# A change to a kernel

A Trainium2 kernel in Tile. Each change is traced through the code before it is run; then its result is given, and at the end why.

## The inputs

From the reference program:

~~~python
D_MODEL = 1024
BATCH = 1
SEQ = 1024
DEPTH = 2
DEC_BATCH = 8
DEC_SEQ = 8
PAST_LEN = 1024
PAGE_SIZE = 128
N_META = 16
EPS = 1e-6
MASK_NEG = -1e30
A_WIDTH = D_MODEL // 2
A_HEAD = 128
A_HEADS = A_WIDTH // A_HEAD
A_CHUNK = 64
B_WIDTH = D_MODEL // 2
CONV_W = 31
C_HEADS = 8
C_HEAD_DIM = 64
C_WIDTH = C_HEADS * C_HEAD_DIM
C_KV_HEADS = 2
C_KV_WIDTH = C_KV_HEADS * C_HEAD_DIM
IDX_HEADS = 4
IDX_DIM = 64
TOPK_MAX = 256
Q_BLOCK = 128
ROPE_THETA = 500000.0
ROT_DIM = C_HEAD_DIM // 4
IDX_SCALE = (IDX_HEADS * IDX_DIM) ** -0.5
IN_SIZES = (A_WIDTH, A_WIDTH, A_WIDTH, A_WIDTH, 2 * B_WIDTH, B_WIDTH, C_WIDTH, C_KV_WIDTH, C_KV_WIDTH, IDX_HEADS * IDX_DIM, IDX_DIM, IDX_HEADS, C_WIDTH, 3 * D_MODEL)
N_IN = sum(IN_SIZES)
F32 = jnp.float32
kernel_name = 'hybrid_hgrn2_conformer_dsa_step'
_drawn_inputs = setup_inputs
def setup_inputs(seed: int = 0) -> dict:
    key = jax.random.key(seed)
    ks = jax.random.split(key, 32)
    n_pages = PAST_LEN // PAGE_SIZE
    used = DEC_BATCH * n_pages
    n_phys = used + max(1, used // 4)
    nrm = jax.random.normal
    page_table = jax.random.permutation(ks[0], n_phys)[:used].reshape(DEC_BATCH, n_pages).astype(jnp.int32)
    return {
        'x_prompt': nrm(ks[1], (BATCH, SEQ, D_MODEL), F32),
        'x_sample': nrm(ks[2], (DEC_BATCH, DEC_SEQ, D_MODEL), F32),
        'cache_k': nrm(ks[3], (DEPTH, n_phys, PAGE_SIZE, C_KV_HEADS, C_HEAD_DIM), F32),
        'cache_v': nrm(ks[4], (DEPTH, n_phys, PAGE_SIZE, C_KV_HEADS, C_HEAD_DIM), F32),
        'cache_kidx': nrm(ks[5], (DEPTH, n_phys, PAGE_SIZE, IDX_DIM), F32),
        'state_hgrn': 0.5 * nrm(ks[6], (DEPTH, DEC_BATCH, A_HEADS, A_HEAD, A_HEAD), F32),
        'state_conv': 0.5 * nrm(ks[7], (DEPTH, DEC_BATCH, CONV_W - 1, B_WIDTH), F32),
        'page_table': page_table,
        'meta_tokens': nrm(ks[8], (N_META, D_MODEL), F32),
        'norm_g': 1.0 + 0.05 * nrm(ks[9], (DEPTH, D_MODEL), F32),
        'w_in': nrm(ks[10], (DEPTH, D_MODEL, N_IN), F32) * D_MODEL ** -0.5,
        'b_in': 0.01 * nrm(ks[11], (DEPTH, N_IN), F32),
        'lb_logits': 0.5 * nrm(ks[12], (DEPTH, A_WIDTH), F32),
        'hgrn_norm_g': 1.0 + 0.05 * nrm(ks[13], (DEPTH, A_HEAD), F32),
        'conv_w': nrm(ks[14], (DEPTH, CONV_W, B_WIDTH), F32) * CONV_W ** -0.5,
        'conv_b': 0.01 * nrm(ks[15], (DEPTH, B_WIDTH), F32),
        'conv_ln_g': 1.0 + 0.05 * nrm(ks[16], (DEPTH, B_WIDTH), F32),
        'conv_ln_b': 0.01 * nrm(ks[17], (DEPTH, B_WIDTH), F32),
        'conv_pw': nrm(ks[18], (DEPTH, B_WIDTH, B_WIDTH), F32) * B_WIDTH ** -0.5,
        'w_pa': nrm(ks[19], (DEPTH, A_WIDTH, D_MODEL), F32) * A_WIDTH ** -0.5,
        'w_pb': nrm(ks[20], (DEPTH, B_WIDTH, D_MODEL), F32) * B_WIDTH ** -0.5,
        'w_pc': nrm(ks[21], (DEPTH, C_WIDTH, D_MODEL), F32) * C_WIDTH ** -0.5,
        'w_out': nrm(ks[22], (DEPTH, D_MODEL, D_MODEL), F32) * D_MODEL ** -0.5,
        'final_norm_g': 1.0 + 0.05 * nrm(ks[23], (D_MODEL,), F32),
    }
def setup_inputs(seed=0):
    import zlib
    import numpy as np
    out = dict(_drawn_inputs(seed))
    spreads = {}
    factors = {'b_in': 2.905,
     'conv_b': 8.0,
     'conv_ln_g': 3.577,
     'conv_ln_b': 22.724,
     'hgrn_norm_g': 2.991}
    for name, (base, spread) in spreads.items():
        noise = np.random.default_rng([zlib.crc32(name.encode()), seed]).standard_normal(out[name].shape)
        drawn = base * np.exp(spread * noise) if base else spread * noise
        out[name] = __import__('jax').numpy.asarray(drawn.astype(out[name].dtype))
    for name, factor in factors.items():
        out[name] = (out[name] * factor).astype(out[name].dtype)
    return out
~~~

## The kernel

This version passes the check below. Parts that the changes do not touch are left out, as marked.

~~~python
import numpy as np
import concourse.bass as bass
import concourse.tile as tile
import concourse.bacc as bacc
from concourse import mybir
import itertools
from contextlib import ExitStack
import concourse._compat as _compat
def _quiet(msg, *args, **kwargs):
    pass
_compat.warn_once_per_call_stack = _quiet
F32 = mybir.dt.float32
F32R = mybir.dt.float32r
BF16 = mybir.dt.bfloat16
I32 = mybir.dt.int32
U8 = mybir.dt.uint8
AF = mybir.ActivationFunctionType
OP = mybir.AluOpType
AX = mybir.AxisListType
PSUM = bass.MemoryType.PSUM
DRAM = bass.MemoryType.DRAM
DEPTH, D, NP, NS, NT = 2, 1024, 1040, 64, 1104
NIN = 8260
O_AQ, O_AF, O_AI, O_AZ, O_GA, O_GG, O_BZ = 0, 512, 1024, 1536, 2048, 2560, 3072
O_C, O_CZ, O_GATE = 3584, 4676, 5188
NTS = [(0, 384), (384, 384), (768, 336)]
TROWS = [128] * 8 + [80]
NEG = -1e30
EPS = 1e-6
CGROUPS = [(O_C + 512, 290), (O_C + 802, 290)]
BLK = {"af": 0, "aq": 4, "az": 8, "ga": 12, "gg": 16, "bz": 20, "v": 24, "q": 28, "cz": 32, "gate": 36, "pw": 60, "pa": 62,
       "pb": 66, "pc": 70, "out": 74}
BCOL = {"aq": 0, "af": 4, "v": 8, "az": 12, "ga": 16, "gg": 20, "bz": 24, "cz": 28, "gate": 32, "q": 217}
NVEC = 93 + 124 + 4
MASK = -2.0 ** 100
FILL = {"n0": 14, "cp": 0, "mw": 0, "ic": 20, "ik": (4, 4, 4), "iq": 2, "is": (4, 4, 4, 4, 4, 4), "iw": 4, "ib": 4, "ir": 4, "in": 24, "ig": 4, "na": (16, 16, 16), "nb": (16, 16, 16),
# ... lines 37 to 39 left out
SIDE = {"t0": (5000, 10000, 10000, 10000, 10000, 10000), "tr": (4200, 4200, 4200, 4200, 4200, 4200, 4200, 2000, 0), "tk": 4200, "ti": (1400, 2800, 2800, 2800, 2800, 2800), "ts": 3000, "na": 4000, "nb": 4000, "nc": 4000,
        "hd": 3000, "hl": (2500, 2500, 2500, 2500, 3000, 5000, 8000), "hs": 1000, "hk": 2000, "ho": 2000, "ht": 2000, "he": 8000,
        "c0": 8000, "cc": 1200, "c1": 6000}
KSEL = 4
DBG = 0
KEEP = 30
ORD = {mybir.EngineType.PE}
CPK = 16
_CONST = {}
def _layout():
    rope_theta, rot, half = 500000.0, 16, 8
    pos = np.concatenate([np.arange(NP), 1024 + np.tile(np.arange(8), 8)]).astype(np.float32)
    inv = (np.float64(rope_theta) ** (-np.arange(half, dtype=np.float64) * 2.0 / rot)).astype(np.float32)
    ang = (pos[:, None] * inv[None]).astype(np.float32).astype(np.float64)
    c, s = np.cos(ang), np.sin(ang)
    rc = np.zeros((9 * 128, 16))
    rs = np.zeros((9 * 128, 16))
    rc[:NT] = np.concatenate([c, c], 1)
    rs[:NT] = np.concatenate([-s, s], 1)
    rc = rc.reshape(9, 128, 16).transpose(1, 0, 2).reshape(128, 144)
    rs = rs.reshape(9, 128, 16).transpose(1, 0, 2).reshape(128, 144)
    rope = np.stack([np.tile(c.T, (16, 1)), np.concatenate([np.tile(-s.T, (8, 1)), np.tile(s.T, (8, 1))], 0)])
# ... lines 62 to 65 left out
    caus = np.where(i[None] <= i[:, None], 0.0, NEG)
    z["caus"] = caus
    lv = []
# ... lines 69 to 71 left out
    up = [[t for t in range(128) if t % (2 * m) >= m] for m in (1, 2, 4, 8, 16)]
    z["lv"] = np.stack([v[:, u] for v, u in zip(lv, up)], 1).astype(np.float64).reshape(128, 320)
    lv8 = np.zeros((128, 4, 80))
# ... lines 75 to 79 left out
    same = (r[:, None] < 16) & (r[None] <= r[:, None])
    seq = (r[:, None] >= 16) & (r[None] >= 16) & ((r[:, None] - 16) // 8 == (r[None] - 16) // 8) & (r[None] <= r[:, None])
    cm80 = np.zeros((128, 80))
    cm80[:80] = np.where(same | seq, 0.0, NEG)
    z["cm80"] = cm80
    selw = np.zeros((128, 3, 128))
    cols = np.zeros((128, 3, 80))
    hsel = np.zeros((128, 3, 4))
# ... lines 88 to 104 left out
    selm = np.zeros((128, 5, 128))
# ... lines 106 to 115 left out
    z["selm"] = selm.reshape(128, 640)
    bd = np.zeros((128, 8))
    for t in range(16, 80):
        bd[t, (t - 16) // 8] = 1
    z["bd"] = bd
    z["p16"] = np.stack([i % 16, i % 16 + 1280], 1)
    off, o = {}, 0
    order = ("rc", "rs", "cm80", "selw", "cols", "hsel", "bd", "p16", "ident", "lv", "lv8", "selm", "caus")
    for k in order:
        off[k] = (o, z[k].shape[1])
        o += z[k].shape[1]
    return np.concatenate([z[k] for k in order], 1).astype(np.float32), off, rope.astype(np.float32)
CONST, COFF, ROPE = _layout()
NCONST = CONST.shape[1]
SCOFF = {}
# ... lines 131 to 134 left out
SCN = _o
def trunk(tc, a, o, depth=DEPTH):
    nc = tc.nc
    V, S, G, T, Y = nc.vector, nc.scalar, nc.gpsimd, nc.tensor, nc.sync
    es = ExitStack()
    def f(x):
        return x.bitcast(F32)
    cst = es.enter_context(tc.tile_pool(name="cst", bufs=1))
    dram = es.enter_context(tc.tile_pool(name="dram", bufs=1, space=DRAM))
    big = es.enter_context(tc.tile_pool(name="big", bufs=1))
    wst = es.enter_context(tc.tile_pool(name="wst", bufs=2))
    sm = es.enter_context(tc.tile_pool(name="sm", bufs=4))
    spl = es.enter_context(tc.tile_pool(name="spl", bufs=2))
    pmm = es.enter_context(tc.tile_pool(name="pmm", bufs=2, space=PSUM))
    ptp = es.enter_context(tc.tile_pool(name="ptp", bufs=3, space=PSUM))
    pac = es.enter_context(tc.tile_pool(name="pac", bufs=1, space=PSUM))
    plg = es.enter_context(ExitStack())
    pair = []
    def banks(n):
        plg.close()
        pair[:] = [plg.enter_context(tc.tile_pool(name="plg", bufs=n, space=PSUM))]
    banks(1)
    def mmt():
        return pmm.tile([128, 512], F32, name="mm", tag="mm")
    turn = itertools.count()
    def dmt():
        return mmt() if next(turn) % 5 < 2 else tpt()
    def lgt():
        return pair[0].tile([128, 1024], F32, name="lg", tag="lg")
    def tpt():
        return ptp.tile([128, 512], F32, name="tp", tag="tp")
    def spt():
        return spl.tile([128, NT], F32, name="sp", tag="sp")
    def wtile(nm, dt=F32R):
        return wst.tile([128, 8, 128], dt, name=nm, tag=nm)
    def act_(out, in_, fn, **kw):
        S.activation(out, in_, fn, **kw)
    XH = big.tile([128, 8, NT], F32R, name="xh", tag="xh")
    XL = big.tile([128, 8, NT], F32R, name="xl", tag="xl")
    def dtile(nm, shape):
        return dram.tile(shape, F32, name=nm, tag=nm)
# ... lines 176 to 184 left out
    def cload(names, nm, eng):
        off = COFF[names[0]][0]
        w = COFF[names[-1]][0] + COFF[names[-1]][1] - off
        t = cst.tile([128, w], F32, name=nm, tag=nm)
        eng.dma_start(t, a["const"][:, off:off + w])
        return {n: t[:, COFF[n][0] - off:COFF[n][0] - off + COFF[n][1]] for n in names}
    ones = cst.tile([128, 128], F32, name="ones", tag="ones")
    V.memset(ones, 1.0)
    eps = cst.tile([128, 1], F32, name="eps", tag="eps")
    V.memset(eps, EPS)
    vec = cst.tile([128, depth, NVEC], F32, name="vec", tag="vec")
    S.dma_start(vec, a["vec"])
    pvs = [(vec[:, l], vec[:, l, 93:217].rearrange("p (j c) -> p j c", c=4)) for l in range(depth)]
    lbs = [None]
    def lower_bounds():
        for l in range(1, depth):
            pv = pvs[0][0]
            l0, l1 = pv[:, 77:81], pv[:, 81:85]
            w = cst.tile([128, 6, 4], F32, name="lbw", tag="lbw")
# ... lines 204 to 215 left out
    def weights(l, blk, eng=None):
        wr, wh, wl = wtile("wr", F32), wtile("wh"), wtile("wl")
        Y.dma_start(wr, a["wp"][l, blk])
        S.copy(wh, wr)
        (eng or G).tensor_tensor(wl, wr, f(wh), op=OP.subtract)
        return wh, wl
    def wchunk(l, blk, eng=None):
        wh, wl = weights(l, blk, eng)
        return lambda k: wh[:, k, :], lambda k: wl[:, k, :]
    def wpair(l, blk):
        wh, wl = weights(l, blk)
        return [(lambda k, j=j: wh[:, 2 * k + j, :], lambda k, j=j: wl[:, 2 * k + j, :]) for j in range(2)]
    def dense1(w, K, xh, xl, nn, slot=None):
        wh, wl = w
        ps = (slot or mmt)()
        for k in range(K):
            T.matmul(ps[:, 0:nn], wh(k), xh(k), start=(k == 0), stop=False)
            T.matmul(ps[:, 0:nn], wh(k), xl(k), start=False, stop=False)
            T.matmul(ps[:, 0:nn], wl(k), xh(k), start=False, stop=(k == K - 1))
        return ps[:, 0:nn]
    def cols_of(t, n0, nn, k0=0):
        return lambda k: t[:, k0 + k, n0:n0 + nn]
    def stream(l, pv, chunks, slot):
        parts = [(c, g) for c in (0, 1) for g in (0, 1)] + [(0, 2), (1, 2)]
        parts += [(c, g) for c in range(2, len(chunks)) for g in range(3)]
        ws, bufs = {}, {}
        def get(i):
            if i < len(chunks) and i not in ws:
                nm, c = chunks[i]
                ws[i] = wchunk(l, BLK[nm] + c, V if i == 2 else G)
        get(0)
        for i, g in parts:
            get(i + 1)
            nm, c = chunks[i]
            bcol = BCOL[nm]
            wh, wl = ws[i]
            if g == 0:
                bufs[i] = spt()
            n0, nn = NTS[g]
            ps = slot[0]()[:, 0:nn]
            sl = slice(n0, n0 + nn)
            for k in range(8):
                T.matmul(ps, wh(k), XH[:, k, sl], start=(k == 0), stop=False)
                T.matmul(ps, wh(k), XL[:, k, sl], start=False, stop=False)
                T.matmul(ps, wl(k), XH[:, k, sl], start=False, stop=(k == 7))
                if k == 7:
                    act_(bufs[i][:, sl], ps, AF.Identity, bias=pv[:, bcol + c:bcol + c + 1])
                    if g == 2:
                        S.dma_start(fD[nm][c], bufs[i])
                yield True
    class Side:
        def __init__(self, gen):
            self.gen, self.debt, self.n = gen, 0, 0
        def __call__(self, key, j=0):
            ns = SIDE[key] if isinstance(key, str) else key
            self.debt += ns[j] if isinstance(ns, tuple) else ns
            while self.debt > 0:
                n = next(self.gen, None)
                if n is None:
                    break
                self.debt -= n
                self.n += 1
            if DBG: HOOK((key, j) if isinstance(key, str) else ("flush", 0), 1)
        def flush(self):
            self(10 ** 9)
    def alternate(*gens):
        gens = list(gens)
        while gens:
            for g in list(gens):
                n = next(g, None)
                if n is None:
                    gens.remove(g)
                else:
                    yield n
    class Filler:
        def __init__(self, gen):
            self.gen, self.steps, self.last = gen, 0, 24 * 60
        def __call__(self, key, j=0):
            n = FILL[key] if isinstance(key, str) else key
            n = n[j] if isinstance(n, tuple) else n
            for _ in range(min(n, self.last - self.steps)):
                if next(self.gen, None) is None:
                    break
                self.steps += 1
            if DBG: HOOK((key, j) if isinstance(key, str) else ("upto", 0))
        def upto(self, chunk):
            self(24 * chunk - self.steps)
    def inv_rms(ps, nn, tmp):
        r = tmp.tile([128, 384], F32, name="rr", tag="rr", bufs=1)
        act_(r[:, 0:nn], ps, AF.Sqrt, scale=1.0 / D, bias=eps[:, 0:1])
        V.reciprocal(r[:, 0:nn], r[:, 0:nn])
        return r
    def norm_group(H, pv, g, r, tmp):
        n0, nn = NTS[g]
        sl = slice(n0, n0 + nn)
        for k in range(8):
            t = tmp.tile([128, 384], F32, name="xn", tag="xn")
            V.scalar_tensor_tensor(t[:, 0:nn], H[:, k, sl], pv[:, 56 + k:57 + k], r[:, 0:nn], op0=OP.mult, op1=OP.mult)
            S.copy(XH[:, k, sl], t[:, 0:nn])
            (G if k % 2 else V).tensor_tensor(XL[:, k, sl], t[:, 0:nn], f(XH[:, k, sl]), op=OP.subtract)
    st0 = ExitStack()
    hpool = st0.enter_context(tc.tile_pool(name="hp", bufs=1))
    tmp0 = st0.enter_context(tc.tile_pool(name="ntmp", bufs=2))
    H0 = hpool.tile([128, 8, NT], F32, name="hT", tag="hT")
    for g, (n0, nn) in enumerate(NTS):
        for kh in range(2):
            Y.dma_start(H0[:, 4 * kh:4 * kh + 4, n0:n0 + nn], a["x"][4 * kh:4 * kh + 4, :, n0:n0 + nn].rearrange("k p n -> p k n"))
        ps = mmt()
        for k in range(8):
            sq = tmp0.tile([128, 384], F32, name="sq", tag="sq")
            if k % 2:
                V.tensor_tensor(sq[:, 0:nn], H0[:, k, n0:n0 + nn], H0[:, k, n0:n0 + nn], op=OP.mult)
            else:
                act_(sq[:, 0:nn], H0[:, k, n0:n0 + nn], AF.Square)
            T.matmul(ps[:, 0:nn], ones, sq[:, 0:nn], start=(k == 0), stop=(k == 7))
        norm_group(H0, pvs[0][0], g, inv_rms(ps[:, 0:nn], nn, tmp0), tmp0)
    cb = cload(("rc", "rs", "cm80", "selw", "cols", "hsel", "bd", "p16"), "cb", S)
    rc, rs = (cb[n].rearrange("p (t d) -> p t d", t=9) for n in ("rc", "rs"))
    selw, cols, hsel = (cb[n].rearrange("p (g m) -> p g m", g=3) for n in ("selw", "cols", "hsel"))
    cm80, bdm, p16 = cb["cm80"], cb["bd"], cb["p16"]
    ident = cload(("ident",), "ident", S)["ident"]
    lvu = cst.tile([128, 5, 64], U8, name="lvu", tag="lvu")
    lv8u = cst.tile([128, 4, 80], U8, name="lv8u", tag="lv8u")
    selm = cst.tile([128, 5, 128], BF16, name="selm", tag="selm")
    caus = cst.tile([128, 128], BF16, name="caus", tag="caus")
    for nm, dst in (("lv", lvu.rearrange("p g m -> p (g m)")), ("lv8", lv8u.rearrange("p g m -> p (g m)")),
                    ("selm", selm.rearrange("p g m -> p (g m)")), ("caus", caus)):
        off, w = COFF[nm]
        t = spt()
        S.dma_start(t[:, 0:w], a["const"][:, off:off + w])
        V.tensor_copy(dst, t[:, 0:w])
    ptr = cst.tile([128, 8], I32, name="ptr", tag="ptr")
    S.dma_start(ptr, a["ptr"])
    rowid = cst.tile([128, depth, 8], I32, name="rowid", tag="rowid")
    for l in range(depth):
        V.tensor_scalar(rowid[:, l], ptr, 16.0, p16[:, l:l + 1], op0=OP.mult, op1=OP.add)
    def layer(l, hst, late):
        pv, cw = pvs[l]
        chunks = [(nm, c) for c in range(4) for nm in ("gg", "ga")]
        chunks += [(nm, h) for h in range(4) for nm in ("v", "af", "aq", "az")]
        chunks += [(nm, c) for nm, n in (("bz", 4), ("q", 4), ("cz", 4), ("gate", 24)) for c in range(n)]
        slot = [dmt]
        fill = Filler(stream(l, pv, chunks, slot))
        fill("n0")
        for _ in late:
            pass
        hst.close()
        cvs, ctr, scs, tks, mbs, dve = (ExitStack() for _ in range(6))
        cvp = cvs.enter_context(tc.tile_pool(name="cv1", bufs=1, side="right"))
        fill.upto(2)
        dve.enter_context(tc.manual_schedule(engines={mybir.EngineType.DVE}))
        taps = Side(conv(l, pv, cw, cvp))
        for c in range(3, 9):
            taps("t0", c - 3)
            fill.upto(c)
        slot[0] = mmt
        ctp = ctr.enter_context(tc.tile_pool(name="ctr", bufs=1, side="right"))
        CTr = ctp.tile([128, 9, 580], F32, name="CTr", tag="CTr")
        fill("cp")
        cproj(l, CTr, taps)
        scp = scs.enter_context(tc.tile_pool(name="scp", bufs=1))
        SC = scp.tile([128, SCN], F32, name="SC", tag="SC")
        SC8 = scp.tile([128, NT], F32, name="SC8", tag="SC8")
# ... lines 379 to 381 left out
        tk1 = tks.enter_context(tc.tile_pool(name="tk1", bufs=1))
# ... lines 383 to 390 left out
        pwp = tks.enter_context(tc.tile_pool(name="pwp", bufs=1))
        with tc.tile_pool(name="hg1", bufs=1, side="right") as h1:
# ... lines 393 to 399 left out
        mbp = mbs.enter_context(tc.tile_pool(name="mbp", bufs=1, side="right"))
        MB = mbp.tile([128, SCN], BF16, name="MB", tag="MB")
        MB8 = mbp.tile([128, NT], BF16, name="MB8", tag="MB8")
        with tc.tile_pool(name="tk2", bufs=1) as tk2:
# ... lines 404 to 411 left out
        fill.last = 24 * 60 - KEEP
# ... lines 413 to 418 left out
    def cproj(l, CTr, taps):
        with tc.tile_pool(name="cpk", bufs=CPK, side="right") as cpk, tc.tile_pool(name="cpr", bufs=2, side="right") as cpr, \
                tc.tile_pool(name="cpt", bufs=2, side="right") as cpt:
            for gi, (c0, w) in enumerate(CGROUPS):
                brep = cpr.tile([128, 290], F32, name="brep", tag="brep")
                Y.dma_start(brep[:, 0:w], a["b_in"][l, c0:c0 + w].partition_broadcast(128))
                ch, cl = [], []
                for k2 in range(4):
                    cr = cpr.tile([128, 2, 290], F32, name="cr", tag="cr")
                    Y.dma_start(cr[:, :, 0:w], a["wc"][l, gi, k2])
                    for k in range(2):
                        h_ = cpk.tile([128, 290], F32R, name="ch", tag="ch")
                        l_ = cpk.tile([128, 290], F32R, name="cl", tag="cl")
# ... lines 432 to 452 left out
    def rope_q():
        qv = fD["q"].rearrange("c (k f) n -> c k f n", k=2)
        rv = [rD[64 * h:64 * h + 64].rearrange("(c k e) n -> c k e n", c=4, k=2) for h in range(2)]
        with tc.tile_pool(name="rq", bufs=1) as rq:
            R, X, C, N = (rq.tile([128, NT], F32, name=nm, tag=nm) for nm in ("R", "X", "C", "N"))
# ... lines 458 to 470 left out
    def rope(x, nh, t, rows, tmp, parts):
        cb = rc[0:rows, t, :].unsqueeze(1).to_broadcast([rows, nh, 16])
        sb = rs[0:rows, t, :].unsqueeze(1).to_broadcast([rows, nh, 16])
        A = tmp.tile([128, 9, 16], F32, name="rA", tag="rA", bufs=1)
        B = tmp.tile([128, 9, 16], F32, name="rB", tag="rB", bufs=1)
        V.tensor_tensor(A[0:rows, 0:nh], x[:, :, 0:16], cb, op=OP.mult)
        V.tensor_tensor(B[0:rows, 0:nh, 0:8], x[:, :, 8:16], sb[:, :, 0:8], op=OP.mult)
        V.tensor_tensor(B[0:rows, 0:nh, 8:16], x[:, :, 0:8], sb[:, :, 8:16], op=OP.mult)
        for h0, h1 in parts:
            V.tensor_tensor(x[:, h0:h1, 0:16], A[0:rows, h0:h1], B[0:rows, h0:h1], op=OP.add)
    def indexer(l, CTr, SC, SC8, fill, taps):
        with tc.tile_pool(name="ixc", bufs=1) as xc, tc.tile_pool(name="ixt", bufs=2) as xt:
            KIH = xc.tile([128, NT], F32R, name="KIH", tag="KIH")
            KIL = xc.tile([128, NT], F32R, name="KIL", tag="KIL")
            ki8 = xc.tile([64, 80], F32, name="ki8", tag="ki8")
            kk = xt.tile([128, 1152], F32, name="rl", tag="rl").rearrange("p (t c) -> p t c", t=9)
# ... lines 487 to 502 left out
            wsc = xc.tile([128, 9, 4], F32, name="wsc", tag="wsc")
# ... lines 504 to 506 left out
            def qstack(t, rows):
# ... lines 508 to 511 left out
                q = xt.tile([128, 2, 2, 128], F32R, name="qs", tag="qs")
# ... lines 513 to 518 left out
                return q, lo, hi
            def qk(dst, q, h, rows, c0, c1):
                j, e = divmod(h, 2)
                T.matmul(dst, q[:, j, e, 0:rows], KIH[:, c0:c1], start=True, stop=False)
                T.matmul(dst, q[64 * e:64 * e + 64, j, e, 0:rows], KIL[64 * e:64 * e + 64, c0:c1], start=False, stop=True)
            ws = xc.tile([128, 3, 80], F32, name="ws", tag="ws")
# ... lines 525 to 529 left out
            for g in range(3):
                m = 128 if g < 2 else 64
                w4 = sm.tile([128, 4], F32, name="w4", tag="w4")
                w1 = sm.tile([128, 1], F32, name="w1", tag="w1")
# ... lines 534 to 537 left out
            for i in range(7, 1, -1):
# ... lines 539 to 541 left out
                for h in range(4):
# ... lines 543 to 549 left out
                    rl = xt.tile([128, 1152], F32, name="rl", tag="rl")
# ... lines 551 to 559 left out
            qs8 = xc.tile([64, 8, 4, 8], F32, name="qs8", tag="qs8")
            qt8 = xc.tile([128, 4, 16], F32R, name="qt8", tag="qt8")
# ... lines 562 to 568 left out
            CH = ((0, 512), (512, 1024), (1024, NT))
            def gather(g, r):
                m = 128 if g < 2 else 64
                pg, pc = lgt(), pac.tile([128, 512], F32, name="ac", tag="ac")
                for (c0, c1), dst in zip(CH, (pg[0:80, 0:512], pg[0:80, 512:1024], pc[0:80, 0:80])):
                    T.matmul(dst, ws[0:m, g, :], r[0:m, c0:c1], start=True, stop=True)
                if g == 0:
                    S.copy(SC8[0:80, 0:1024], pg[0:80])
                    V.tensor_tensor(SC8[0:80, 1024:NT], pc[0:80, 0:80], cm80[0:80], op=OP.add)
                else:
                    V.tensor_tensor(SC8[0:80, 0:1024], SC8[0:80, 0:1024], pg[0:80], op=OP.add)
                    V.tensor_tensor(SC8[0:80, 1024:NT], SC8[0:80, 1024:NT], pc[0:80, 0:80], op=OP.add)
            fill("iw")
            kraw = sample_kidx(l, 0, xt)
            for g in range(2):
# ... lines 584 to 596 left out
                r = xt.tile([128, 1152], F32, name="rl", tag="rl")
# ... lines 598 to 608 left out
            r = xt.tile([128, 1152], F32, name="rl", tag="rl")
# ... lines 610 to 613 left out
            fill("in")
    def gather_rows(dst, cache, l, bb):
        src = cache.rearrange("l n (g s) h d -> (l n g) (s h d)", s=8) if len(cache.shape) == 5 else \
            cache.rearrange("l n (g s) d -> (l n g) (s d)", s=8)
        G.indirect_dma_start(out=dst, out_offset=None, in_=src,
                             in_offset=bass.IndirectOffsetOnAxis(ap=rowid[:, l, bb:bb + 1], axis=0))
    def sample_kidx(l, bb, xt):
        raw = xt.tile([128, 8, 64], F32, name="kir", tag="kir")
        gather_rows(raw.rearrange("p s d -> p (s d)"), a["cache_kidx"], l, bb)
        ps = tpt()
        for j in range(4):
            T.transpose(ps[:, 128 * j:128 * j + 128], raw[:, 2 * j:2 * j + 2, :].rearrange("p j d -> p (j d)"), ident)
        def keys():
            ki = xt.tile([64, 1024], F32, name="kib", tag="kib", bufs=1)
            kv = ki.rearrange("p (n j e) -> p e j n", j=4, e=2)
            S.copy(kv[:, 0], ps[0:64].rearrange("p (j n) -> p j n", j=4))
            S.copy(kv[:, 1], ps[64:128].rearrange("p (j n) -> p j n", j=4))
            return ki
        return keys
    def segments(SC, SC8):
        return [(SC8[0:80], NT, 80)] + [(SC[:, SCOFF[i]:SCOFF[i] + 128 * (i + 1)], 128 * (i + 1), 128) for i in range(2, 8)]
    def topk(SC, SC8, t1):
        F = t1.tile([128, 7], I32, name="F", tag="F")
        segs = segments(SC, SC8)
        def steps(j0, j1):
            M = t1.tile([128, 7], I32, name="M", tag=f"M{j0}")
            cnt = t1.tile([128, 7], F32, name="cnt", tag=f"cnt{j0}")
# ... lines 641 to 643 left out
            for bit in range(31, -1, -1):
                for j in range(j0, j1):
                    s, n, rows = segs[j]
                    jk = t1.tile([128, NT], BF16, name="jk", tag="jk")
# ... lines 648 to 655 left out
    def topk_masks(SC, SC8, MB, MB8, F, t1):
        v = F.bitcast(F32)
        cnt = t1.tile([128, 7], F32, name="cnt", tag="cnt")
        need = t1.tile([128, 7], F32, name="need", tag="need")
        mbs = [MB8[0:80]] + [MB[:, SCOFF[i]:SCOFF[i] + 128 * (i + 1)] for i in range(2, 8)]
        for j, (s, n, rows) in enumerate(segments(SC, SC8)):
            r = slice(0, rows)
            le = t1.tile([128, NT], BF16, name="le", tag="jk")
            eq = t1.tile([128, NT], BF16, name="eq", tag="eq")
            cs = t1.tile([128, NT], F32, name="cs", tag="cs")
# ... lines 666 to 676 left out
    def attention(l, MB, MB8, fill):
        with ExitStack() as st:
            ac = st.enter_context(tc.tile_pool(name="atc", bufs=1))
            at = st.enter_context(tc.tile_pool(name="att", bufs=2))
            prs = st.enter_context(ExitStack())
            pp = prs.enter_context(tc.tile_pool(name="atp", bufs=8))
            def ptile(nm="P"):
                return pp.tile([128, 1024], F32, name=nm, tag="P")
# ... lines 685 to 688 left out
            KD = [ac.tile([128, 1024], F32R, name=f"KD{k}", tag=f"KD{k}") for k in range(2)]
            KL = ac.tile([128, 1024], F32R, name="KL", tag="KL")
# ... lines 691 to 700 left out
            VS = [ac.tile([128, 8, 128], F32R, name=f"VS{k}", tag=f"VS{k}") for k in range(2)]
# ... lines 702 to 706 left out
            def queries(i):
                qr = at.tile([128, 4, 128], F32, name="qr", tag="qr")
                Y.dma_start(qr, fD["q"][:, :, 128 * i:128 * i + 128].rearrange("c p n -> p c n"))
                Q = at.tile([128, 2, 4, 128], F32R, name="Q", tag="Q")
                lo, hi = qr[0:64], qr[64:128]
                act_(Q[0:64, 0], lo, AF.Copy, scale=0.125)
                act_(Q[64:128, 1], hi, AF.Copy, scale=0.125)
                V.scalar_tensor_tensor(Q[64:128, 0], lo, 0.125, f(Q[0:64, 0]), op0=OP.mult, op1=OP.subtract)
                V.scalar_tensor_tensor(Q[0:64, 1], hi, 0.125, f(Q[64:128, 1]), op0=OP.mult, op1=OP.subtract)
                return Q
            banks(2)
            def scores(Q, i, k, c):
                n = 128 * (i + 1)
                p = ptile()
                nm = sm.tile([128, 4], F32, name="nm", tag="nm")
# ... lines 722 to 726 left out
                for j, (c0, c1) in enumerate(parts):
                    ps = pair[0].tile([128, 512], F32, name="sc", tag="sc")[:, 0:c1 - c0]
# ... lines 729 to 741 left out
            def values(P, i, k, oc):
                def turned(kt):
                    ps = tpt()
                    for c in range(4):
                        T.transpose(ps[:, 128 * c:128 * c + 128], P[c][:, 128 * kt:128 * kt + 128], ident)
                    ph = at.tile([128, 512], F32R, name="ph", tag="ph", bufs=3)
                    pl = at.tile([128, 512], F32R, name="pl", tag="pl", bufs=3)
                    S.copy(ph, ps)
                    V.tensor_tensor(pl, ps, f(ph), op=OP.subtract)
                    return ph, pl
                acc = pac.tile([128, 512], F32, name="ac", tag="ac")
# ... lines 753 to 771 left out
            Q = queries(7)
            fill("aq")
            for i in range(7, -1, -1):
                oc = at.tile([128, 4, 128], F32, name="oc", tag="oc")
                for k in range(2):
                    if k:
                        Qn = queries(i - 1) if i else None
                    P = []
# ... lines 780 to 790 left out
                Q = Qn
# ... lines 792 to 795 left out
            attend_tail(l, MB8, ac, at, prs.enter_context(tc.tile_pool(name="akv", bufs=2)), fill)
    def attend_tail(l, MB8, ac, at, akv, fill):
        qr = at.tile([128, 4, 128], F32, name="qr", tag="qr")[:, :, 0:80]
        Y.dma_start(qr, fD["q"][:, :, 1024:NT].rearrange("c p n -> p c n"))
        kv8 = at.tile([80, 256], F32, name="kv8", tag="kv8")
# ... lines 801 to 803 left out
        kT8 = at.tile([128, 80], F32, name="kT8", tag="kT8")
        S.copy(kT8, pk[:, 0:80])
        qb = at.tile([128, 8, 2, 4, 8], F32, name="qb", tag="Q")
        qt = at.tile([128, 2, 4, 16], F32, name="qt", tag="oc")
# ... lines 808 to 814 left out
        oc = at.tile([128, 4, 80], F32, name="oc8", tag="ph", bufs=3)
        kvv = kvD[0:8].rearrange("t p c -> p t c")
        def load(g):
            raw = []
            for e in range(2 if g < 4 else 1):
                kr = akv.tile([128, 1024], F32, name="kr", tag="kr")
                vr = akv.tile([128, 1024], F32, name="vr", tag="vr", bufs=6)
# ... lines 822 to 829 left out
        def keys(g, raw):
            kv = []
            for e, (kr, vr) in enumerate(raw):
                kc = ac.tile([128, 1024], F32, name="kc", tag=f"KD{e}")
# ... lines 834 to 845 left out
        def scores(gi, g, kv):
# ... lines 847 to 858 left out
            p = ac.tile([128, 1024], F32, name="p8", tag=("KL", "VS1")[gi % 2])
            px2 = at.tile([128, 80], F32, name="px2", tag="px2")
            st = sm.tile([128, 8], F32, name="st", tag="st")
# ... lines 862 to 870 left out
        def turned(g, p, px2):
            pT = ac.tile([128, 1024], F32, name="pT", tag="VS0")
            pTx = at.tile([80, 128], F32, name="pTx", tag="pTx")
# ... lines 874 to 885 left out
        def values(g, kv, pT, pTx, st):
            acc = pac.tile([128, 512], F32, name="ac", tag="ac")
# ... lines 888 to 894 left out
            on = at.tile([128, 64], F32, name="on", tag="on")
# ... lines 896 to 900 left out
        def outputs(g, on):
            po = tpt()
            T.transpose(po[0:64, 0:128], on, ident)
            for k in range(2):
                r = slice(64 * k, 64 * k + 64)
                if g == 4:
                    S.copy(oc[r, :, 0:16], po[0:64, 64 * k:64 * k + 64].rearrange("p (c q) -> p c q", c=4))
                else:
                    src = po[0:64, 0:128].rearrange("p (e k c q) -> p e k c q", e=2, k=2, c=4)
                    for e in range(2):
                        b = 2 * g + e
                        S.copy(oc[r, :, 16 + 8 * b:24 + 8 * b], src[:, e, k])
        order = (4, 0, 1, 2, 3)
# ... lines 914 to 917 left out
        last = None
# ... lines 919 to 934 left out
        on = values(*last)
# ... lines 936 to 938 left out
    def hgrn_head(l, h, pv, h1, fill, side):
        def flat(t):
            return t.rearrange("p a b -> p (a b)")[:, 0:NT]
        Q = h1.tile([128, NT], F32, name="hQ", tag="hQ")
        K = h1.tile([128, NT], F32, name="hK", tag="hK")
        Gt = h1.tile([128, NT], F32, name="hG", tag="hG")
        VK = h1.tile([128, 9, 128], F32, name="VK", tag="VK")
        A = h1.tile([128, 8, 128], F32, name="hA", tag="hA")
        A8 = h1.tile([80, 80], F32, name="hA8", tag="hA8")
        TT = h1.tile([128, 1104], F32, name="hT_", tag="hT_")
        KT = h1.tile([128, 9, 128], F32, name="KT", tag="KT")
        St = h1.tile([128, 9, 128], F32, name="St", tag="St")
        s0 = h1.tile([128, 8, 128], F32, name="s0", tag="s0")
        az = h1.tile([128, NT], F32, name="az", tag="az")
# ... lines 953 to 971 left out
        def up(x, m):
            return x.rearrange("p (n e m) -> p n e m", e=2, m=m)[:, :, 1, :]
# ... lines 974 to 989 left out
        V.tensor_tensor(Q, Q, Gt, op=OP.mult)
# ... lines 991 to 1018 left out
            def bc(x):
                return x.unsqueeze(2).to_broadcast([128, nb, m])
# ... lines 1021 to 1043 left out
        ps = pac.tile([128, 512], F32, name="ac", tag="ac")
# ... lines 1045 to 1049 left out
        oa = h1.tile([128, NT], F32, name="oa", tag="hG")
# ... lines 1051 to 1056 left out
        at = pac.tile([128, 512], F32, name="ac", tag="ac")
# ... lines 1058 to 1061 left out
        sq = h1.tile([128, 1024], F32, name="osq", tag="hA")
        st = h1.tile([128, 16], F32, name="ost", tag="ost")
# ... lines 1064 to 1066 left out
        sq8 = h1.tile([128, 80], F32, name="osq8", tag="osq8")
        act_(sq8, at[:, 0:80], AF.Square)
        fill("ho")
        ps = tpt()
# ... lines 1071 to 1089 left out
        vbd = h1.tile([80, 8, 128], F32, name="vbd", tag="vbd")
        G.tensor_tensor(vbd, VK[0:80, 8, :].unsqueeze(1).to_broadcast([80, 8, 128]),
                        bdm[0:80].unsqueeze(2).to_broadcast([80, 8, 128]), op=OP.mult)
        ps = lgt()
# ... lines 1094 to 1100 left out
    def conv(l, pv, cw, c1):
        def gated(c):
            up = c1.tile([128, 1070], F32, name="up", tag="up", bufs=2)
            us = c1.tile([128, 8, 38], F32, name="us", tag="us", bufs=2)
            y = c1.tile([128, NT], F32, name="cy", tag="cy", bufs=2)
            sr = c1.tile([128, 2, 8, 30], F32, name="sr", tag="sr")
# ... lines 1107 to 1136 left out
    def conv_norm(pv, c1, g, fill, side):
        n0, nn = NTS[g]
        yg = []
        for c2 in range(2):
            t = c1.tile([128, 1070], F32, name="up", tag="up", bufs=2)[:, 0:768].rearrange("p (c n) -> p c n", c=2)
            Y.dma_start(t[:, :, 0:nn], yD[2 * c2:2 * c2 + 2, :, n0:n0 + nn].rearrange("c p n -> p c n"))
            yg += [t[:, 0, 0:nn], t[:, 1, 0:nn]]
        mu, sq = (c1.tile([128, NT], F32, name="cy", tag="cy", bufs=2)[:, 0:768].rearrange("p (c n) -> p c n", c=2)[:, :, 0:nn]
                  for _ in range(2))
        mu, r = mu[:, 0], mu[:, 1]
        ps = tpt()
# ... lines 1148 to 1152 left out
        ps = tpt()
# ... lines 1154 to 1161 left out
        def gate(c):
            V.scalar_tensor_tensor(yg[c], yg[c], pv[:, 72 + c:73 + c], sq[:, c % 2], op0=OP.add, op1=OP.mult)
            Y.dma_start(yD[c, :, n0:n0 + nn], yg[c])
# ... lines 1165 to 1172 left out
    def pointwise(l, pwp):
        pw = []
        for i in range(2):
            wr = wtile("wr", F32)
            wh, wl = (pwp.tile([128, 8, 128], F32R, name=nm, tag=f"{nm}{i}") for nm in ("ph", "pl"))
            Y.dma_start(wr, a["wp"][l, BLK["pw"] + i])
            S.copy(wh, wr)
            G.tensor_tensor(wl, wr, f(wh), op=OP.subtract)
            pw += [(lambda k, j=j, w=wh: w[:, 2 * k + j, :], lambda k, j=j, w=wl: w[:, 2 * k + j, :]) for j in range(2)]
        return pw
    def conv_out(l, pv, pw, fill, masks):
        with tc.tile_pool(name="cv2", bufs=2) as c2:
            def load(g):
                n0, nn = NTS[g]
                sl = slice(n0, n0 + nn)
                yg, bz, BH, BL = (c2.tile([128, 4, 384], dt, name=nm, tag=nm, bufs=bf)[:, :, 0:nn]
# ... lines 1189 to 1192 left out
                def rest():
                    V.tensor_tensor(BL, yg, f(BH), op=OP.subtract)
                    act_(yg, bz, AF.Sigmoid)
                    G.tensor_tensor(bz, bz, yg, op=OP.mult)
                    return bz, BH, BL
# ... lines 1198 to 1215 left out
    def merge(l, pv, fill):
        last = l == depth - 1
        hst = ExitStack()
        zp = hst.enter_context(tc.tile_pool(name="mz", bufs=1))
        z = zp.tile([128, 8, NT], F32, name="z", tag="z")
        ZL = [zp.tile([128, 4, NT], F32R, name=f"zl{j}", tag=f"zl{j}") for j in range(2)]
        with tc.tile_pool(name="m2", bufs=4) as m2, tc.tile_pool(name="m3", bufs=2) as m3, \
                tc.manual_schedule(engines={mybir.EngineType.DVE}):
            def branch(src, dh, dl, withz):
                for n0, nn in NTS:
                    sl = slice(n0, n0 + nn)
                    for c in range(4):
                        br = m2.tile([128, 384], F32, name="br", tag="br")
                        Y.dma_start(br[:, 0:nn], src[c, :, sl])
                        if withz:
                            cz = m3.tile([128, 384], F32, name="czt", tag="czt")
                            sg = m3.tile([128, 384], F32, name="szt", tag="ysq")
# ... lines 1233 to 1240 left out
            def product(bi, wn, xh, xl, evac, side=()):
                side = iter(side)
                for cp in range(4):
                    ws = wpair(l, BLK[wn] + cp)
                    for j in range(2):
                        c = 2 * cp + j
                        for g, (n0, nn) in enumerate(NTS):
                            gt = m2.tile([128, 384], F32, name="gt", tag="gt", bufs=6)
# ... lines 1249 to 1256 left out
            def eva(c, sl, ps, gt):
                V.tensor_tensor(z[:, c, sl], ps, gt, op=OP.mult)
            def evb(c, sl, ps, gt):
                V.tensor_tensor(gt, ps, gt, op=OP.mult)
                (V if sl.start else G).tensor_tensor(z[:, c, sl], z[:, c, sl], gt, op=OP.add)
            behind = []
            def low():
                c, sl = behind.pop(0)
                V.tensor_tensor(ZL[c // 4][:, c % 4, sl], z[:, c, sl], f(XH[:, c, sl]), op=OP.subtract)
            def evc(c, sl, ps, gt):
                V.tensor_tensor(gt, ps, gt, op=OP.mult)
                (V if c == 7 else G).tensor_tensor(z[:, c, sl], z[:, c, sl], gt, op=OP.add)
                S.copy(XH[:, c, sl], z[:, c, sl])
                behind.append((c, sl))
                if len(behind) > 2:
                    low()
# ... lines 1273 to 1281 left out
        ntmp = hst.enter_context(tc.tile_pool(name="ntmp", bufs=2))
        fill("mw")
        def norms(gs, acc, sqs):
            for g in gs:
                n0, nn = NTS[g]
                ps = mmt()
                T.matmul(ps[:, 0:nn], ones, acc[g][:, 0:nn], start=True, stop=False)
                T.matmul(ps[:, 0:nn], ones, sqs[g][:, 0:nn], start=False, stop=True)
                r = inv_rms(ps[:, 0:nn], nn, ntmp)
                if last:
                    final_group(z, pv, g, r, ntmp)
                else:
                    norm_group(z, pvs[l + 1][0], g, r, ntmp)
                yield
        late = iter(())
        for gs in ((0, 1), (2,)):
            c0, c1 = NTS[gs[0]][0], NTS[gs[-1]][0] + NTS[gs[-1]][1]
            acc = {g: ntmp.tile([128, 384], F32, name="acc", tag="acc") for g in gs}
            sqs = {}
            for c in range(8):
# ... lines 1302 to 1304 left out
                for g in gs:
# ... lines 1306 to 1309 left out
                    sq = acc[g] if c == 0 else ntmp.tile([128, 384], F32, name="sq", tag="sq")
# ... lines 1311 to 1320 left out
    def final_group(z, pv, g, r, tmp):
        n0, nn = NTS[g]
        for k in range(8):
            V.scalar_tensor_tensor(z[:, k, n0:n0 + nn], z[:, k, n0:n0 + nn], pv[:, 85 + k:86 + k], r[:, 0:nn],
                                   op0=OP.mult, op1=OP.mult)
            Y.dma_start(o["y"][k, :, n0:n0 + nn], z[:, k, n0:n0 + nn])
    hst, late = st0, ()
    with tc.manual_schedule(engines=ORD) if ORD else ExitStack():
        for l in range(depth):
            hst, late = layer(l, hst, late)
        for _ in late:
# ... lines 1332 to 1334 left out
def _arrange(x):
    def rows(w):
        return w.reshape(w.shape[0] // 128, 128, -1)
    def chunks(w, n):
        k, c = w.shape[0] // 128, w.shape[1] // n
        return w.reshape(k, 128, c, n).transpose(2, 1, 0, 3).reshape(c, 128, k * n)
# ... lines 1341 to 1347 left out
        cols = [w[:, s:s + 512] for s in (O_AF, O_AQ, O_AZ, O_GA, O_GG, O_BZ, O_AI)]
# ... lines 1349 to 1359 left out
    for n in ("cache_k", "cache_v", "cache_kidx"):
        r[n] = x[n]
    r["ptr"] = np.repeat(x["page_table"].T, 16, 0)
    r["state_hgrn"] = x["state_hgrn"].transpose(0, 2, 3, 1, 4)
    r["state_conv"] = x["state_conv"].transpose(0, 3, 1, 2).reshape(DEPTH, 4, 128, 8, 30)
    r["const"] = CONST
    return {k: np.ascontiguousarray(v) for k, v in r.items()}
_OUTS = [("y", (8, 128, NT)), ("kv", (DEPTH, NT, 256)), ("ki", (DEPTH, NT, 64)), ("p_hgrn", (DEPTH, 4, 128, 128)),
         ("p_conv", (DEPTH, 4, 128, 30)), ("s_hgrn", (DEPTH, 4, 128, 8, 128)), ("s_conv", (DEPTH, 4, 128, 8, 30))]
def _results(r):
    y = r["y"].reshape(D, NT).T
    kv, ki = r["kv"].reshape(DEPTH, NT, 2, 2, 64), r["ki"]
    p = [kv[:, None, :NP, 0], kv[:, None, :NP, 1], ki[:, None, :NP], r["p_hgrn"][:, None],
         r["p_conv"].reshape(DEPTH, 1, 512, 30).transpose(0, 1, 3, 2)]
    s = [kv[:, NP:, 0].reshape(DEPTH, 8, 8, 2, 64), kv[:, NP:, 1].reshape(DEPTH, 8, 8, 2, 64), ki[:, NP:].reshape(DEPTH, 8, 8, 64),
         r["s_hgrn"].transpose(0, 3, 1, 2, 4), r["s_conv"].reshape(DEPTH, 512, 8, 30).transpose(0, 2, 3, 1)]
    return tuple(np.ascontiguousarray(v) for v in [y[None, 16:NP], y[NP:].reshape(8, 8, D)] + p + s)
def kernel(**inputs):
# ... lines 1378 to 1380 left out
    for name, x in _arrange({k: np.asarray(v) for k, v in inputs.items()}).items():
        arrays[f"in_{name}"] = x
        a[name] = nc.dram_tensor(f"in_{name}", x.shape, mybir.dt.from_np(x.dtype), kind="ExternalInput").ap()
    for name, shape in _OUTS:
        o[name] = nc.dram_tensor(f"out_{name}", shape, F32, kind="ExternalOutput").ap()
# ... lines 1386 to 1390 left out
~~~

## The check

Each version is built for the chip and then run in the instruction-level simulator with its race detector on. The run must end, and the outputs must be finite and agree with the reference within bounds. A version can fail by a data race, a semaphore race, a deadlock, NaN or inf, wrong values, a read of memory that it has not written, or a refusal by the build. The simulator fills memory that was never written with NaN and refuses most reads of bytes that still belong to an earlier tile. Tile gives a tile its slot at its first write; tiles of one tag take their slots in the order in which the code first writes them, while other ready work may be reordered; a deadlock over slots is found when the kernel is built. The race detector takes semaphore waits and drains, with what follows from them, as order. Queue order serves between TensorE's matmuls and transposes, except in the row-tile case below; on another engine it does not order a compute instruction's write after an earlier compute instruction's read, whatever the distance. It also counts as data races, when nothing orders them, two engines on one PSUM bank and 32-partition quadrant, reads included; two matmuls from different row tiles of one tiling mode into one bank and quadrant; and two Pool instructions in which different Q7 cores both read or both write the same 16 partitions, the cores being counted from each operand's start partition. A wait on an engine's compute instruction covers its earlier compute instructions. Most reads of SBUF or PSUM bytes last written under another tensor's name are refused, padding included.

## Change 1, to the kernel above

~~~diff
--- before.py
+++ after.py
@@ -1,4 +1,5 @@
 import numpy as np
+from ml_dtypes import bfloat16
 import concourse.bass as bass
 import concourse.tile as tile
 import concourse.bacc as bacc
@@ -33,7 +34,7 @@
 BCOL = {"aq": 0, "af": 4, "v": 8, "az": 12, "ga": 16, "gg": 20, "bz": 24, "cz": 28, "gate": 32, "q": 217}
 NVEC = 93 + 124 + 4
 MASK = -2.0 ** 100
-FILL = {"n0": 14, "cp": 0, "mw": 0, "ic": 20, "ik": (4, 4, 4), "iq": 2, "is": (4, 4, 4, 4, 4, 4), "iw": 4, "ib": 4, "ir": 4, "in": 24, "ig": 4, "na": (16, 16, 16), "nb": (16, 16, 16),
+FILL = {"s0": 8, "s1": 8, "n0": 14, "cp": 0, "mw": 0, "ic": 20, "ik": (4, 4, 4), "iq": 2, "is": (4, 4, 4, 4, 4, 4), "iw": 4, "ib": 4, "ir": 4, "in": 24, "ig": 4, "na": (16, 16, 16), "nb": (16, 16, 16),
         "nc": (16, 16, 16), "h0": (24, 24, 24, 24), "hv": 3, "hd": 9, "hl": (8, 10, 10, 8, 11, 10, 9), "hk": 8, "hs": 10, "ho": 6,
         "ht": 6, "he": 0, "c0": 40, "c1": (20, 20, 60), "aq": 10, "av": (3, 3, 2, 2, 2, 2, 2, 2), "a0": 4, "as": (2, 2, 2, 2, 1, 1, 0, 0),
         "tl": 4, "tk": 0, "ts": (2, 2, 2, 2, 2), "tt": (0, 1, 1, 1, 1), "tp": (2, 2, 2, 2, 4, 3), "to": 3}
@@ -43,6 +44,7 @@
 KSEL = 4
 DBG = 0
 KEEP = 30
+EDGE = {mybir.EngineType.DVE, mybir.EngineType.Activation}
 ORD = {mybir.EngineType.PE}
 CPK = 16
 _CONST = {}
@@ -120,12 +122,13 @@
     z["bd"] = bd
     z["p16"] = np.stack([i % 16, i % 16 + 1280], 1)
     off, o = {}, 0
-    order = ("rc", "rs", "cm80", "selw", "cols", "hsel", "bd", "p16", "ident", "lv", "lv8", "selm", "caus")
+    order = ("rc", "rs", "cm80", "selw", "cols", "hsel", "bd", "p16", "ident")
     for k in order:
         off[k] = (o, z[k].shape[1])
         o += z[k].shape[1]
-    return np.concatenate([z[k] for k in order], 1).astype(np.float32), off, rope.astype(np.float32)
-CONST, COFF, ROPE = _layout()
+    return (np.concatenate([z[k] for k in order], 1).astype(np.float32), off, rope.astype(np.float32),
+            np.concatenate([z["lv"], z["lv8"]], 1).astype(np.uint8), np.concatenate([z["selm"], z["caus"]], 1).astype(bfloat16))
+CONST, COFF, ROPE, CU8, CBF = _layout()
 NCONST = CONST.shape[1]
 SCOFF = {}
 _o = 0
@@ -236,7 +239,7 @@
     def cols_of(t, n0, nn, k0=0):
         return lambda k: t[:, k0 + k, n0:n0 + nn]
     def stream(l, pv, chunks, slot):
-        parts = [(c, g) for c in (0, 1) for g in (0, 1)] + [(0, 2), (1, 2)]
+        parts = [(c, g) for g in range(3) for c in (0, 1)]
         parts += [(c, g) for c in range(2, len(chunks)) for g in range(3)]
         ws, bufs = {}, {}
         def get(i):
@@ -244,8 +247,11 @@
                 nm, c = chunks[i]
                 ws[i] = wchunk(l, BLK[nm] + c, V if i == 2 else G)
         get(0)
+        get(1)
+        yield True
         for i, g in parts:
-            get(i + 1)
+            if i or g:
+                get(i + 1)
             nm, c = chunks[i]
             bcol = BCOL[nm]
             wh, wl = ws[i]
@@ -317,48 +323,67 @@
     hpool = st0.enter_context(tc.tile_pool(name="hp", bufs=1))
     tmp0 = st0.enter_context(tc.tile_pool(name="ntmp", bufs=2))
     H0 = hpool.tile([128, 8, NT], F32, name="hT", tag="hT")
-    for g, (n0, nn) in enumerate(NTS):
-        for kh in range(2):
-            Y.dma_start(H0[:, 4 * kh:4 * kh + 4, n0:n0 + nn], a["x"][4 * kh:4 * kh + 4, :, n0:n0 + nn].rearrange("k p n -> p k n"))
+    def squares(g):
+        n0, nn = NTS[g]
         ps = mmt()
         for k in range(8):
             sq = tmp0.tile([128, 384], F32, name="sq", tag="sq")
-            if k % 2:
+            if k % 2 and g == 0:
                 V.tensor_tensor(sq[:, 0:nn], H0[:, k, n0:n0 + nn], H0[:, k, n0:n0 + nn], op=OP.mult)
             else:
                 act_(sq[:, 0:nn], H0[:, k, n0:n0 + nn], AF.Square)
             T.matmul(ps[:, 0:nn], ones, sq[:, 0:nn], start=(k == 0), stop=(k == 7))
-        norm_group(H0, pvs[0][0], g, inv_rms(ps[:, 0:nn], nn, tmp0), tmp0)
-    cb = cload(("rc", "rs", "cm80", "selw", "cols", "hsel", "bd", "p16"), "cb", S)
-    rc, rs = (cb[n].rearrange("p (t d) -> p t d", t=9) for n in ("rc", "rs"))
-    selw, cols, hsel = (cb[n].rearrange("p (g m) -> p g m", g=3) for n in ("selw", "cols", "hsel"))
-    cm80, bdm, p16 = cb["cm80"], cb["bd"], cb["p16"]
-    ident = cload(("ident",), "ident", S)["ident"]
-    lvu = cst.tile([128, 5, 64], U8, name="lvu", tag="lvu")
-    lv8u = cst.tile([128, 4, 80], U8, name="lv8u", tag="lv8u")
-    selm = cst.tile([128, 5, 128], BF16, name="selm", tag="selm")
-    caus = cst.tile([128, 128], BF16, name="caus", tag="caus")
-    for nm, dst in (("lv", lvu.rearrange("p g m -> p (g m)")), ("lv8", lv8u.rearrange("p g m -> p (g m)")),
-                    ("selm", selm.rearrange("p g m -> p (g m)")), ("caus", caus)):
-        off, w = COFF[nm]
-        t = spt()
-        S.dma_start(t[:, 0:w], a["const"][:, off:off + w])
-        V.tensor_copy(dst, t[:, 0:w])
-    ptr = cst.tile([128, 8], I32, name="ptr", tag="ptr")
-    S.dma_start(ptr, a["ptr"])
-    rowid = cst.tile([128, depth, 8], I32, name="rowid", tag="rowid")
-    for l in range(depth):
-        V.tensor_scalar(rowid[:, l], ptr, 16.0, p16[:, l:l + 1], op0=OP.mult, op1=OP.add)
+        return ps[:, 0:nn]
+    def start(ps):
+        for g in range(3):
+            norm_group(H0, pvs[0][0], g, inv_rms(ps, NTS[g][1], tmp0), tmp0)
+            if g < 2:
+                yield "s0"
+                ps = squares(g + 1)
+                yield "s1"
+    for g, (n0, nn) in enumerate(NTS):
+        for kh in range(2):
+            Y.dma_start(H0[:, 4 * kh:4 * kh + 4, n0:n0 + nn], a["x"][4 * kh:4 * kh + 4, :, n0:n0 + nn].rearrange("k p n -> p k n"))
+    consts = {}
+    rc = rs = selw = cols = hsel = cm80 = bdm = ident = lvu = lv8u = selm = caus = rowid = None
+    def constants():
+        consts.update(cload(("rc", "rs", "cm80", "selw", "cols", "hsel", "bd", "p16"), "cb", S))
+        consts.update(cload(("ident",), "ident", S))
+        for nm, dt, parts in (("cu8", U8, (("lv", 320), ("lv8", 320))), ("cbf", BF16, (("selm", 640), ("caus", 128)))):
+            t = cst.tile([128, sum(w for _, w in parts)], dt, name=nm, tag=nm)
+            S.dma_start(t, a[nm])
+            n = 0
+            for k, w in parts:
+                consts[k], n = t[:, n:n + w], n + w
+        ptr = cst.tile([128, 8], I32, name="ptr", tag="ptr")
+        S.dma_start(ptr, a["ptr"])
+        rowid = consts["rowid"] = cst.tile([128, depth, 8], I32, name="rowid", tag="rowid")
+        for l in range(depth):
+            V.tensor_scalar(rowid[:, l], ptr, 16.0, consts["p16"][:, l:l + 1], op0=OP.mult, op1=OP.add)
     def layer(l, hst, late):
+        nonlocal rc, rs, selw, cols, hsel, cm80, bdm, ident, lvu, lv8u, selm, caus, rowid
         pv, cw = pvs[l]
         chunks = [(nm, c) for c in range(4) for nm in ("gg", "ga")]
         chunks += [(nm, h) for h in range(4) for nm in ("v", "af", "aq", "az")]
         chunks += [(nm, c) for nm, n in (("bz", 4), ("q", 4), ("cz", 4), ("gate", 24)) for c in range(n)]
         slot = [dmt]
         fill = Filler(stream(l, pv, chunks, slot))
-        fill("n0")
-        for _ in late:
-            pass
+        with tc.manual_schedule(engines=EDGE):
+            if l == 0:
+                ps = squares(0)
+                late = start(ps)
+            next(fill.gen)
+            for key in late:
+                if key:
+                    fill(key)
+            if l == 0:
+                constants()
+                rc, rs, selw, cols, hsel, cm80, bdm, ident, lvu, lv8u, selm, caus, rowid = (
+                    consts[n] for n in ("rc", "rs", "selw", "cols", "hsel", "cm80", "bd", "ident", "lv", "lv8", "selm", "caus",
+                                        "rowid"))
+                rc, rs = (t.rearrange("p (t d) -> p t d", t=9) for t in (rc, rs))
+                selw, cols, hsel = (t.rearrange("p (g m) -> p g m", g=3) for t in (selw, cols, hsel))
+                lvu, lv8u, selm = (t.rearrange("p (g m) -> p g m", g=n) for t, n in ((lvu, 5), (lv8u, 4), (selm, 5)))
         hst.close()
         cvs, ctr, scs, tks, mbs, dve = (ExitStack() for _ in range(6))
         cvp = cvs.enter_context(tc.tile_pool(name="cv1", bufs=1, side="right"))
@@ -1282,6 +1307,8 @@
         ntmp = hst.enter_context(tc.tile_pool(name="ntmp", bufs=2))
         fill("mw")
         def norms(gs, acc, sqs):
+            if gs == (2,) and not last:
+                yield "n0"
             for g in gs:
                 n0, nn = NTS[g]
                 ps = mmt()
@@ -1292,7 +1319,7 @@
                     final_group(z, pv, g, r, ntmp)
                 else:
                     norm_group(z, pvs[l + 1][0], g, r, ntmp)
-                yield
+                yield None
         late = iter(())
         for gs in ((0, 1), (2,)):
             c0, c1 = NTS[gs[0]][0], NTS[gs[-1]][0] + NTS[gs[-1]][1]
@@ -1362,7 +1389,7 @@
     r["ptr"] = np.repeat(x["page_table"].T, 16, 0)
     r["state_hgrn"] = x["state_hgrn"].transpose(0, 2, 3, 1, 4)
     r["state_conv"] = x["state_conv"].transpose(0, 3, 1, 2).reshape(DEPTH, 4, 128, 8, 30)
-    r["const"] = CONST
+    r["const"], r["cu8"], r["cbf"] = CONST, CU8, CBF
     return {k: np.ascontiguousarray(v) for k, v in r.items()}
 _OUTS = [("y", (8, 128, NT)), ("kv", (DEPTH, NT, 256)), ("ki", (DEPTH, NT, 64)), ("p_hgrn", (DEPTH, 4, 128, 128)),
          ("p_conv", (DEPTH, 4, 128, 30)), ("s_hgrn", (DEPTH, 4, 128, 8, 128)), ("s_conv", (DEPTH, 4, 128, 8, 30))]
~~~

### Trace

1. The diff in order:
- Import of `bfloat16`; FILL gains "s0" and "s1", 8 steps each; `EDGE` names DVE and Activation.
- `_layout` drops lv, lv8, selm and caus from the float constant and returns them as uint8 and bf16 arrays (128x640 and 128x768).
- `stream`: the first six parts become (0,0),(1,0),(0,1),(1,1),(0,2),(1,2); `get(0)`, `get(1)` and a `yield True` come first; `get(i + 1)` runs unless i and g are both 0. Tags wr, wh, wl, sp, mm, tp.
- Prologue: `squares`, `start` and `constants` become functions; x loads stay ahead; constants are loaded by DMA without `spt()` or a cast.
- `layer`: an EDGE manual schedule wraps squares, norms, fills and constants.
- `norms` yields "n0" for group 2 when not last; otherwise None. `_arrange` adds cu8 and cbf.

2. Constants. Does every new name get written before it is read? `constants()` writes tiles cu8, cbf, cb, ident, ptr and rowid by DMA or by `V.tensor_scalar`, then `nonlocal` rebinds the thirteen names, and the first printed users (`rope`, `indexer`) run later in `layer`. Widths: lv 5*64 = 320, lv8 4*80 = 320, selm 5*128 = 640, caus 128. The sum 640 for cu8 and 768 for cbf matches the concatenated arrays. Each DMA has one dtype on both sides, so the HWDGE cast limit that the Trainium skill states is not touched. The 0/1 values survive uint8, and the caus rounding to bf16 moves to the host. Closed by `S.dma_start(t, a[nm])` with `r["cu8"], r["cbf"]` supplied. Rest of `_layout` and `kernel` is partly left out.

3. PSUM slots at layer 0, tag mm, two slots. `squares(0)` takes A. Part (0,0) uses `dmt`, turn 0, so B. `squares(1)` needs A, freed by the Sqrt of `inv_rms`, already earlier in code. Part (1,0), turn 1, needs B, freed by the Identity activation at k == 7 of (0,0). Parts (0,1) and (1,1) take turns 2 and 3, tag tp. `squares(2)` finds both slots freed earlier in code, by the Identity activation of (1,0) and by the second Sqrt. No tile is asked for before the code that frees it, so this order is consistent.

4. sp slots: two parts open at once, chunks 0 and 1, with `bufs[i] = spt()` at g == 0. Two slots suffice until chunk 2, whose first activation follows (1,2). The old `spt()` uses by the constants are gone, so nothing competes here.

5. Weight slots, run by hand at layer 0. `wst` has bufs=2, tags wr, wh, wl. `next(fill.gen)` runs `get(0)` and `get(1)`: `S.copy(wh, wr)` for chunk 0 takes wh slot 0, for chunk 1 slot 1; the wl subtractions are on G. Then the first yield.
- `start` runs `norm_group` for g = 0 and yields "s0": 8 steps are k = 0..7 of part (0,0). There `if i or g` is false, so no get.
- `squares(1)`, then "s1": the first of these 8 steps enters part (1,0). Here i = 1, so `get(2)` runs.
- `get(2)` calls `wchunk(l, ..., V if i == 2 else G)`: `Y.dma_start(wr, ...)`, `S.copy(wh, wr)` on ACT, `V.tensor_tensor(wl, ...)` on DVE.

6. Question: can the third wh and wl be written at that place? The third wh needs the slot of chunk 0 or 1 to be released, and a release waits on all accessors. Chunk 0's wh is still read by parts (0,1) and (0,2); chunk 1's by (1,0), (1,1) and (1,2). So the earliest free slot comes after the last matmul of (0,2).

7. What (0,2) needs: `XH[:, k, sl]` with columns 768 to 1104, written by `S.copy(XH[:, k, sl], t[:, 0:nn])` in `norm_group` for g = 2. Even (0,1) needs group 1, columns 384 to 768. In code both come after the "s1" step that issued `get(2)`: `start` resumes to g = 1 only after the fill returns.

8. Might ACT run those later copies first? In the old code it could: ACT was outside any manual schedule here, and "n0" gave 14 steps, (0,0) and six of (0,1), which never reached `get(2)` before `late` was exhausted. Now `with tc.manual_schedule(engines=EDGE)` covers ACT and DVE, the form already used to hold PE and DVE to code order. Held so, ACT stops at `S.copy(wh)` of chunk 2, and group 1's Sqrt and XH copies stand behind it. DVE likewise stops at the wl subtraction of chunk 2, with group 1's reciprocal and `scalar_tensor_tensor` behind.

9. The cycle: ACT copy of wh for chunk 2 waits for the slot; the slot waits for matmuls (0,1) and (0,2); those wait for XH of groups 1 and 2; these wait for ACT and DVE instructions queued behind the copy. PE order does not matter to it, so whether the nested schedule keeps PE manual changes nothing.

10. Layer 1, briefly: `norms` yields "n0" before group 2, 14 steps: (0,0) whole and six of (1,0). The first of those six calls `get(2)` again, ahead of group 2's XH copies, while (0,2) needs them. The same ring would form there.

11. Other places. `late` at the end of the run is iterated with values ignored, so the string yield is harmless; "n0" is skipped when `last`. For the sq tag, bufs 2, each write waits for an earlier ones matmul in code order, so it drains. The `rr` tile, bufs=1, is last read by group g's norm before the next group's Sqrt. The chaining of `late` in `merge` is left out, but layer 0 needs none of it.

12. Weighing: constants, PSUM and sp slots close. The ring over wh and wl slots follows from bufs=2, the new part order, EDGE, and the s0 and s1 fills that reach `get(2)` at (1,0) ahead of the norms of groups 1 and 2, on every schedule that respects code order on ACT. The forecast is a deadlock over slots, which the build should find; the remaining doubt is how strictly the manual schedule holds ACT.

Verdict before the run: it deadlocks (chance of passing: 8 in 100).

### Result

The version deadlocked.

~~~text
DeadlockException: Deadlock detected!
Tile up_1588 (needed by I-1592, InstMemset from kernel.py::1132) is waiting for a slot of tag 'up' (without tag= or offset=, a tile's tag is its name) of pool 'cv1' (bufs=2); all of that tag's slots are held by up_505, up_723.
Tile sr_726 (needed by I-731, InstDMACopy from kernel.py::1136) is waiting for a slot of tag 'sr' (without tag= or offset=, a tile's tag is its name) of pool 'cv1' (bufs=1); all of that tag's slots are held by sr_508.
Tile wr_629 (needed by I-632, InstDMACopy from kernel.py::221) is waiting for a slot of tag 'wr' (without tag= or offset=, a tile's tag is its name) of pool 'wst' (bufs=2); all of that tag's slots are held by wr_250, wr_529.
Tile wh_251 (needed by I-254, InstTensorCopy from kernel.py::222) is waiting for a slot of tag 'wh' (without tag= or offset=, a tile's tag is its name) of pool 'wst' (bufs=2); all of that tag's slots are held by wh_152, wh_158.
If the tiles on a line above must be live at the same time, raise bufs= for their tag or give some of them another tag.
  line 1413, in kernel: with tile.TileContext(nc) as tc:
~~~

## Trying a fix

Steps 6 to 9 found it: wh_251, held up by wh_152 and wh_158, is chunk 2's copy from `get(2)` in part (1,0). The repair can request chunk 2 after part (0,2). Moving the call in `stream` also mends layer 1 and keeps EDGE.

~~~diff
--- before.py
+++ after.py
@@ -251,5 +251,5 @@
         yield True
         for i, g in parts:
-            if i or g:
+            if i > 1 or g == 2:
                 get(i + 1)
             nm, c = chunks[i]
~~~

Parts (0,0) to (1,1) now request no weights, and (0,2) finds chunk 1 present. `get(2)` runs at (1,2), after the 32 steps of s0 and s1, group 2's norm and (0,2)'s matmuls, so its slot waits only on earlier code. In layer 1, 14 steps stop before it too. Chunk 3 still follows (1,2). The waits on wr, up and sr should clear with it; the remaining risk is a fault hidden in the nested schedule or left-out merge lines. Chance of passing: 84 in 100.

The patched version passed the check.

The pass confirms that moving `get(2)` to part (1,2) breaks the ring at layer 0, and layer 1 also builds and runs; the patched version was not run on a chip. The patch cures the fault for the check. It gives up only the earlier request of chunk 2's weights, which used to come at part (1,0). A third slot for wh and wl might serve instead, but its SBUF room is untested.

## Why change 1 failed

The rule is two slots per tag (`bufs=2` of `wst`) plus code order on ACT: a copy that fills a reused slot must not stand ahead of ACT work that the slot's remaining readers need. It comes from the code and the message.

Before the change, 14 steps ended inside (0,1), so `get(2)` came after `late`. The schedule open at the start of `layer`, `ORD`, held only PE, and the old prologue was traced before it opened.

On a chip. The build stops while the instructions are being ordered, so no program exists and nothing reaches a chip.

The trace in hindsight. The trace's forecast was right. Step 5 decided it by running the fills by hand to `get(2)` at (1,0), and steps 6 to 9 closed the ring; the message's wh line bears them out.

The result agrees with step 12 on ACT but does not alone settle how strictly it is held. DVE, also in `EDGE`, stops at chunk 2's wl subtraction, which reads the blocked wh, ahead of group 1's reciprocal, and that closes a ring too. The message does not name that half.

Step 10's second ring, at layer 1, rests partly on how `merge` chains `late`, left out, and no run shows it. The patched version lacks it, since 14 steps no longer reach `get(2)`.

To carry over. When a change reorders the consumers of a tag with few slots or fixes the order of an engine that fills it, find the step at which the first fill that must reuse a slot is issued. Check that any work of that engine which the slot's remaining readers need, directly or through other engines, is issued before that fill.
